# Earlier building of the convolution stationaries on the Vector engine, and high-part products issued ahead of the low parts in the FFN gate/up loop

A Trainium2 kernel in raw Bass, reviewed for correctness before it was run.

## The reference

~~~python
import math
import jax, jax.numpy as jnp
from jax import lax
import numpy as np
D_MODEL = 1024
BATCH = 1
SEQ = 256
DEPTH = 2
D_FF = 2816
N_NORMS = 6
EPS = 1e-6
HEAD_DIM = 64
CONV_CH = 512
CONV_K = 31
SWA_HQ = 8
SWA_HKV = 2
SWA_G = SWA_HQ // SWA_HKV
WINDOW = 128
BLK = 128
FOX_H = 16
AB_IN = 2 * CONV_CH + SWA_HQ * HEAD_DIM + 2 * SWA_HKV * HEAD_DIM
AB_OUT = CONV_CH + SWA_HQ * HEAD_DIM
FOX_IN = 3 * FOX_H * HEAD_DIM + FOX_H
FOX_OUT = FOX_H * HEAD_DIM
NEG = -1e30
def _rmsnorm(x, g):
    xf = x.astype(jnp.float32)
    y = xf * lax.rsqrt(jnp.mean(xf * xf, axis=-1, keepdims=True) + EPS)
    return (y * g.astype(jnp.float32)).astype(x.dtype)
def _swiglu(x, wg, wu, wd):
    return (jax.nn.silu(x @ wg) * (x @ wu)) @ wd
def _alibi_slopes(n):
    return jnp.asarray([2.0 ** (-8.0 * (i + 1) / n) for i in range(n)], dtype=jnp.float32)
def _conv_module(u, gate, w, b, ln_g, ln_b):
    a = u * jax.nn.sigmoid(gate)
    y = lax.conv_general_dilated(
        a, w.reshape(CONV_K, 1, CONV_CH).astype(a.dtype),
        window_strides=(1,), padding=[(CONV_K - 1, 0)],
        dimension_numbers=("NWC", "WIO", "NWC"),
        feature_group_count=CONV_CH) + b
    yf = y.astype(jnp.float32)
    mu = jnp.mean(yf, axis=-1, keepdims=True)
    var = jnp.mean(jnp.square(yf - mu), axis=-1, keepdims=True)
    yf = (yf - mu) * lax.rsqrt(var + EPS) * ln_g.astype(jnp.float32) + ln_b.astype(jnp.float32)
    return jax.nn.silu(yf).astype(u.dtype)
def _swa_sinks(q, k, v, sinks):
    b, s, _, dh = q.shape
    nb = s // BLK
    qb = q.reshape(b, nb, BLK, SWA_HKV, SWA_G, dh)
    kb = k.reshape(b, nb, BLK, SWA_HKV, dh)
    vb = v.reshape(b, nb, BLK, SWA_HKV, dh)
    pad = ((0, 0), (1, 0), (0, 0), (0, 0), (0, 0))
    kk = jnp.concatenate([jnp.pad(kb, pad)[:, :-1], kb], axis=2)
    vv = jnp.concatenate([jnp.pad(vb, pad)[:, :-1], vb], axis=2)
    sc = jnp.einsum("bnqhgd,bnkhd->bnhgqk", qb, kk).astype(jnp.float32) / math.sqrt(dh)
    t_loc = jnp.arange(BLK)[:, None]
    s_loc = jnp.arange(2 * BLK)[None, :]
    dist = t_loc + BLK - s_loc
    valid = (dist >= 0) & (dist < WINDOW)
    mask = valid[None] & ((jnp.arange(nb)[:, None, None] > 0) | (s_loc >= BLK)[None])
    slopes = _alibi_slopes(SWA_HQ).reshape(SWA_HKV, SWA_G)
    sc = sc - slopes[:, :, None, None] * dist.astype(jnp.float32)
    sc = jnp.where(mask[None, :, None, None], sc, NEG)
    sink = jnp.broadcast_to(sinks.astype(jnp.float32).reshape(SWA_HKV, SWA_G)[None, None, :, :, None, None],
                            sc.shape[:-1] + (1,))
    p = jax.nn.softmax(jnp.concatenate([sc, sink], axis=-1), axis=-1)[..., :-1]
    o = jnp.einsum("bnhgqk,bnkhd->bnqhgd", p.astype(v.dtype), vv)
    return o.reshape(b, s, SWA_HQ * dh)
def _fox_attention(q, k, v, zf, b_f):
    b, s, h, dh = q.shape
    nb = s // BLK
    qh = q.transpose(0, 2, 1, 3)
    kh = k.transpose(0, 2, 1, 3)
    vh = v.transpose(0, 2, 1, 3)
    logf = jax.nn.log_sigmoid(zf.astype(jnp.float32) + b_f.astype(jnp.float32))
    c = jnp.cumsum(logf.transpose(0, 2, 1), axis=-1)
    key_pos = jnp.arange(s)
    def one_block(i):
        start = i * BLK
        qs = lax.dynamic_slice_in_dim(qh, start, BLK, axis=2)
        cs = lax.dynamic_slice_in_dim(c, start, BLK, axis=2)
        sc = jnp.einsum("bhqd,bhkd->bhqk", qs, kh).astype(jnp.float32) / math.sqrt(dh)
        sc = sc + cs[..., :, None] - c[..., None, :]
        tpos = start + jnp.arange(BLK)
        sc = jnp.where(tpos[:, None] >= key_pos[None, :], sc, NEG)
        p = jax.nn.softmax(sc, axis=-1)
        return jnp.einsum("bhqk,bhkd->bhqd", p.astype(vh.dtype), vh)
    o = lax.map(one_block, jnp.arange(nb))
    return o.transpose(1, 0, 3, 2, 4).reshape(b, s, h * dh)
def _mixer_even(h, w_in, conv_w, conv_b, ln_g, ln_b, sinks, w_out):
    b, s, _ = h.shape
    z = h @ w_in
    o0 = CONV_CH
    o1 = o0 + CONV_CH
    o2 = o1 + SWA_HQ * HEAD_DIM
    o3 = o2 + SWA_HKV * HEAD_DIM
    u, gate = z[..., :o0], z[..., o0:o1]
    q = z[..., o1:o2].reshape(b, s, SWA_HQ, HEAD_DIM)
    k = z[..., o2:o3].reshape(b, s, SWA_HKV, HEAD_DIM)
    v = z[..., o3:].reshape(b, s, SWA_HKV, HEAD_DIM)
    a_out = _conv_module(u, gate, conv_w, conv_b, ln_g, ln_b)
    b_out = _swa_sinks(q, k, v, sinks)
    return jnp.concatenate([a_out, b_out], axis=-1) @ w_out
def _mixer_odd(h, w_in, b_f, w_out):
    b, s, _ = h.shape
    z = h @ w_in
    hd = FOX_H * HEAD_DIM
    q = z[..., :hd].reshape(b, s, FOX_H, HEAD_DIM)
    k = z[..., hd:2 * hd].reshape(b, s, FOX_H, HEAD_DIM)
    v = z[..., 2 * hd:3 * hd].reshape(b, s, FOX_H, HEAD_DIM)
    zf = z[..., 3 * hd:]
    return _fox_attention(q, k, v, zf, b_f) @ w_out
def first_inputs(seed: int = 0) -> dict:
    key = jax.random.key(seed)
    ks = jax.random.split(key, 16)
    n_even = (DEPTH + 1) // 2
    n_odd = DEPTH // 2
    f32 = jnp.float32
    nrm = lambda k, shp, fan: jax.random.normal(k, shp, f32) * fan ** -0.5
    return {
        "x": jax.random.normal(ks[0], (BATCH, SEQ, D_MODEL), f32),
        "norm_g": 1.0 + 0.05 * jax.random.normal(ks[1], (DEPTH, N_NORMS, D_MODEL), f32),
        "ffn_w_gate": nrm(ks[2], (DEPTH, 2, D_MODEL, D_FF), D_MODEL),
        "ffn_w_up": nrm(ks[3], (DEPTH, 2, D_MODEL, D_FF), D_MODEL),
        "ffn_w_down": nrm(ks[4], (DEPTH, 2, D_FF, D_MODEL), D_FF),
        "ab_w_in": nrm(ks[5], (n_even, D_MODEL, AB_IN), D_MODEL),
        "conv_w": nrm(ks[6], (n_even, CONV_K, CONV_CH), CONV_K),
        "conv_b": 0.02 * jax.random.normal(ks[7], (n_even, CONV_CH), f32),
        "conv_ln_g": 1.0 + 0.05 * jax.random.normal(ks[8], (n_even, CONV_CH), f32),
        "conv_ln_b": 0.02 * jax.random.normal(ks[9], (n_even, CONV_CH), f32),
        "swa_sinks": 0.5 * jax.random.normal(ks[10], (n_even, SWA_HQ), f32),
        "ab_w_out": nrm(ks[11], (n_even, AB_OUT, D_MODEL), AB_OUT),
        "fox_w_in": nrm(ks[12], (n_odd, D_MODEL, FOX_IN), D_MODEL),
        "fox_b_f": jax.random.uniform(ks[13], (n_odd, FOX_H), f32, 1.0, 6.0),
        "fox_w_out": nrm(ks[14], (n_odd, FOX_OUT, D_MODEL), FOX_OUT),
    }
def first_block(x, norm_g, ffn_w_gate, ffn_w_up, ffn_w_down, ab_w_in, conv_w, conv_b,
              conv_ln_g, conv_ln_b, swa_sinks, ab_w_out, fox_w_in, fox_b_f, fox_w_out):
    for l in range(DEPTH):
        g = norm_g[l]
        h = _swiglu(_rmsnorm(x, g[0]), ffn_w_gate[l, 0], ffn_w_up[l, 0], ffn_w_down[l, 0])
        x = x + 0.5 * _rmsnorm(h, g[1])
        h = _rmsnorm(x, g[2])
        if l % 2 == 0:
            i = l // 2
            h = _mixer_even(h, ab_w_in[i], conv_w[i], conv_b[i], conv_ln_g[i], conv_ln_b[i],
                            swa_sinks[i], ab_w_out[i])
        else:
            i = l // 2
            h = _mixer_odd(h, fox_w_in[i], fox_b_f[i], fox_w_out[i])
        x = x + _rmsnorm(h, g[3])
        h = _swiglu(_rmsnorm(x, g[4]), ffn_w_gate[l, 1], ffn_w_up[l, 1], ffn_w_down[l, 1])
        x = x + 0.5 * _rmsnorm(h, g[5])
    return x
CHUNK = 64
N_A_LAYERS = DEPTH // 2
N_B_LAYERS = DEPTH - N_A_LAYERS
A_HEADS = 8
A_DQK = D_MODEL // 16
A_DV = D_MODEL // 8
A_QK = A_HEADS * A_DQK
A_V = A_HEADS * A_DV
A_IN = 2 * A_QK + 2 * A_V + 2 * A_HEADS
B_HEADS = 16
B_DH = D_MODEL // B_HEADS
B_DIM = B_HEADS * B_DH
LEFT_CHUNKS = 8
BAND = (LEFT_CHUNKS + 1) * CHUNK
MAX_REL = 256
N_REL = 2 * MAX_REL + 1
D_FF_2 = -(-8 * D_MODEL // (3 * 256)) * 256
NEG_INIT = -1e30
def rmsnorm(x, g):
    x32 = x.astype(jnp.float32)
    y = x32 * lax.rsqrt(jnp.mean(x32 * x32, axis=-1, keepdims=True) + EPS) * g.astype(jnp.float32)
    return y.astype(x.dtype)
def swiglu(h, w_gate, w_up, w_down):
    return (jax.nn.silu(h @ w_gate) * (h @ w_up)) @ w_down
def mlstm_mixer(h, w_in, b_gate, g_head, w_out):
    B, S, _ = h.shape
    nc = S // CHUNK
    proj = h @ w_in
    q = proj[..., :A_QK].astype(jnp.float32).reshape(B, S, A_HEADS, A_DQK)
    k = proj[..., A_QK:2 * A_QK].astype(jnp.float32).reshape(B, S, A_HEADS, A_DQK) * (A_DQK ** -0.5)
    v = proj[..., 2 * A_QK:2 * A_QK + A_V].astype(jnp.float32).reshape(B, S, A_HEADS, A_DV)
    o_pre = proj[..., 2 * A_QK + A_V:2 * A_QK + 2 * A_V]
    gates = proj[..., 2 * A_QK + 2 * A_V:].astype(jnp.float32) + b_gate.astype(jnp.float32)
    i_log = gates[..., :A_HEADS]
    f_log = jax.nn.log_sigmoid(gates[..., A_HEADS:])
    def to_chunks(t):
        return t.reshape(B, nc, CHUNK, A_HEADS, -1).transpose(1, 0, 3, 2, 4)
    def gate_chunks(t):
        return t.reshape(B, nc, CHUNK, A_HEADS).transpose(1, 0, 3, 2)
    tri = jnp.tril(jnp.ones((CHUNK, CHUNK), dtype=bool))
    def step(carry, xs):
        C, n, m = carry
        qc, kc, vc, ic, fc = xs
        b = jnp.cumsum(fc, axis=-1)
        logD = b[..., :, None] - b[..., None, :] + ic[..., None, :]
        logD = jnp.where(tri, logD, -jnp.inf)
        inter = b + m[..., None]
        m_j = jnp.maximum(inter, jnp.max(logD, axis=-1))
        D = jnp.exp(logD - m_j[..., None])
        w_inter = jnp.exp(inter - m_j)
        s = jnp.einsum('bhld,bhsd->bhls', qc, kc) * D
        num = jnp.einsum('bhls,bhsv->bhlv', s, vc) + w_inter[..., None] * jnp.einsum('bhvd,bhld->bhlv', C, qc)
        den = jnp.sum(s, axis=-1) + w_inter * jnp.einsum('bhd,bhld->bhl', n, qc)
        h_out = num / jnp.maximum(jnp.abs(den), jnp.exp(-m_j))[..., None]
        bL = b[..., -1]
        a = bL[..., None] - b + ic
        m_new = jnp.maximum(bL + m, jnp.max(a, axis=-1))
        wa = jnp.exp(a - m_new[..., None])
        decay = jnp.exp(bL + m - m_new)
        C_new = decay[..., None, None] * C + jnp.einsum('bhs,bhsv,bhsd->bhvd', wa, vc, kc)
        n_new = decay[..., None] * n + jnp.einsum('bhs,bhsd->bhd', wa, kc)
        return (C_new, n_new, m_new), h_out
    init = (jnp.zeros((B, A_HEADS, A_DV, A_DQK), jnp.float32),
            jnp.zeros((B, A_HEADS, A_DQK), jnp.float32),
            jnp.full((B, A_HEADS), NEG_INIT, jnp.float32))
    _, hs = lax.scan(step, init, (to_chunks(q), to_chunks(k), to_chunks(v),
                                  gate_chunks(i_log), gate_chunks(f_log)))
    hs = hs.transpose(1, 0, 3, 2, 4).reshape(B, S, A_HEADS, A_DV)
    hs = hs * lax.rsqrt(jnp.mean(hs * hs, axis=-1, keepdims=True) + EPS)
    hs = hs.reshape(B, S, A_V) * g_head.astype(jnp.float32)
    hs = jax.nn.sigmoid(o_pre.astype(jnp.float32)) * hs
    return hs.astype(h.dtype) @ w_out
def chunked_relpos_attention(h, w_q, rel_table, w_o, k_sh, v_sh):
    B, S, _ = h.shape
    nc = S // CHUNK
    q = (h @ w_q).reshape(B, S, B_HEADS, B_DH) * (B_DH ** -0.5)
    q_chunks = q.reshape(B, nc, CHUNK, B_HEADS, B_DH).transpose(1, 0, 2, 3, 4)
    pad = ((0, 0), (LEFT_CHUNKS * CHUNK, 0), (0, 0), (0, 0))
    k_pad = jnp.pad(k_sh, pad)
    v_pad = jnp.pad(v_sh, pad)
    qi = jnp.arange(CHUNK)[:, None]
    kj = jnp.arange(BAND)[None, :]
    dist = LEFT_CHUNKS * CHUNK + qi - kj
    rel_idx = jnp.clip(dist, -MAX_REL, MAX_REL) + MAX_REL
    bias = rel_table.astype(jnp.float32)[:, rel_idx]
    def one_chunk(args):
        c, qc = args
        start = c * CHUNK
        kb = lax.dynamic_slice_in_dim(k_pad, start, BAND, axis=1)
        vb = lax.dynamic_slice_in_dim(v_pad, start, BAND, axis=1)
        s = jnp.einsum('bqhd,bkhd->bhqk', qc, kb).astype(jnp.float32) + bias
        valid = (start - LEFT_CHUNKS * CHUNK + jnp.arange(BAND)) >= 0
        s = jnp.where(valid, s, -jnp.inf)
        p = jax.nn.softmax(s, axis=-1)
        return jnp.einsum('bhqk,bkhd->bqhd', p.astype(vb.dtype), vb)
    out = lax.map(one_chunk, (jnp.arange(nc), q_chunks))
    out = out.transpose(1, 0, 2, 3, 4).reshape(B, S, B_DIM)
    return out @ w_o
def second_inputs(seed: int = 0) -> dict:
    key = jax.random.key(seed)
    ks = jax.random.split(key, 20)
    nrm = jax.random.normal
    f32 = jnp.float32
    x = nrm(ks[0], (BATCH, SEQ, D_MODEL), f32)
    a_w_in = nrm(ks[1], (N_A_LAYERS, D_MODEL, A_IN), f32) * D_MODEL ** -0.5
    a_b_gate = jnp.concatenate([0.1 * nrm(ks[2], (N_A_LAYERS, A_HEADS), f32),
                                3.0 + 0.5 * nrm(ks[3], (N_A_LAYERS, A_HEADS), f32)], axis=-1)
    a_g_head = 1.0 + 0.05 * nrm(ks[4], (N_A_LAYERS, A_V), f32)
    a_w_out = nrm(ks[5], (N_A_LAYERS, A_V, D_MODEL), f32) * A_V ** -0.5
    b_w_q = nrm(ks[6], (N_B_LAYERS, D_MODEL, B_DIM), f32) * D_MODEL ** -0.5
    b_rel_bias = 0.1 * nrm(ks[7], (N_B_LAYERS, B_HEADS, N_REL), f32)
    b_w_o = nrm(ks[8], (N_B_LAYERS, B_DIM, D_MODEL), f32) * B_DIM ** -0.5
    kv_norm_g = 1.0 + 0.05 * nrm(ks[9], (D_MODEL,), f32)
    w_kv = nrm(ks[10], (D_MODEL, 2 * B_DIM), f32) * D_MODEL ** -0.5
    norm_mix_g = 1.0 + 0.05 * nrm(ks[11], (DEPTH, D_MODEL), f32)
    norm_ffn_g = 1.0 + 0.05 * nrm(ks[12], (DEPTH, D_MODEL), f32)
    ffn_w_gate = nrm(ks[13], (DEPTH, D_MODEL, D_FF_2), f32) * D_MODEL ** -0.5
    ffn_w_up = nrm(ks[14], (DEPTH, D_MODEL, D_FF_2), f32) * D_MODEL ** -0.5
    ffn_w_down = nrm(ks[15], (DEPTH, D_FF_2, D_MODEL), f32) * D_FF_2 ** -0.5
    final_norm_g = 1.0 + 0.05 * nrm(ks[16], (D_MODEL,), f32)
    return {"x": x, "a_w_in": a_w_in, "a_b_gate": a_b_gate, "a_g_head": a_g_head,
            "a_w_out": a_w_out, "b_w_q": b_w_q, "b_rel_bias": b_rel_bias, "b_w_o": b_w_o,
            "kv_norm_g": kv_norm_g, "w_kv": w_kv, "norm_mix_g": norm_mix_g,
            "norm_ffn_g": norm_ffn_g, "ffn_w_gate": ffn_w_gate, "ffn_w_up": ffn_w_up,
            "ffn_w_down": ffn_w_down, "final_norm_g": final_norm_g}
def second_block(x, a_w_in, a_b_gate, a_g_head, a_w_out, b_w_q, b_rel_bias, b_w_o,
              kv_norm_g, w_kv, norm_mix_g, norm_ffn_g, ffn_w_gate, ffn_w_up,
              ffn_w_down, final_norm_g):
    B, S, _ = x.shape
    h = x
    k_sh = None
    v_sh = None
    for l in range(DEPTH):
        if l == N_A_LAYERS:
            kv = rmsnorm(h, kv_norm_g) @ w_kv
            k_sh = kv[..., :B_DIM].reshape(B, S, B_HEADS, B_DH)
            v_sh = kv[..., B_DIM:].reshape(B, S, B_HEADS, B_DH)
        hn = rmsnorm(h, norm_mix_g[l])
        if l < N_A_LAYERS:
            h = h + mlstm_mixer(hn, a_w_in[l], a_b_gate[l], a_g_head[l], a_w_out[l])
        else:
            j = l - N_A_LAYERS
            h = h + chunked_relpos_attention(hn, b_w_q[j], b_rel_bias[j], b_w_o[j], k_sh, v_sh)
        h = h + swiglu(rmsnorm(h, norm_ffn_g[l]), ffn_w_gate[l], ffn_w_up[l], ffn_w_down[l])
    return rmsnorm(h, final_norm_g)
def setup_inputs(seed=0):
    out = dict(first_inputs(seed))
    for name, value in second_inputs(seed + 1).items():
        if name != "x":
            out[name + "_2"] = value
    return out
def reference(
    x, norm_g, ffn_w_gate, ffn_w_up, ffn_w_down, ab_w_in, conv_w, conv_b, conv_ln_g, conv_ln_b,
    swa_sinks, ab_w_out, fox_w_in, fox_b_f, fox_w_out, a_w_in_2, a_b_gate_2, a_g_head_2,
    a_w_out_2, b_w_q_2, b_rel_bias_2, b_w_o_2, kv_norm_g_2, w_kv_2, norm_mix_g_2, norm_ffn_g_2,
    ffn_w_gate_2, ffn_w_up_2, ffn_w_down_2, final_norm_g_2,
):
    x = first_block(
        x, norm_g, ffn_w_gate, ffn_w_up, ffn_w_down, ab_w_in, conv_w, conv_b, conv_ln_g,
        conv_ln_b, swa_sinks, ab_w_out, fox_w_in, fox_b_f, fox_w_out,
    )
    return second_block(
        x, a_w_in_2, a_b_gate_2, a_g_head_2, a_w_out_2, b_w_q_2, b_rel_bias_2, b_w_o_2,
        kv_norm_g_2, w_kv_2, norm_mix_g_2, norm_ffn_g_2, ffn_w_gate_2, ffn_w_up_2, ffn_w_down_2,
        final_norm_g_2,
    )
_drawn_inputs = setup_inputs
def setup_inputs(seed=0):
    import zlib
    import numpy as np
    out = dict(_drawn_inputs(seed))
    spreads = {}
    factors = {'a_g_head_2': 4.106, 'b_rel_bias_2': 8.0, 'kv_norm_g_2': 5.711}
    for name, (base, spread) in spreads.items():
        noise = np.random.default_rng([zlib.crc32(name.encode()), seed]).standard_normal(out[name].shape)
        drawn = base * np.exp(spread * noise) if base else spread * noise
        out[name] = __import__('jax').numpy.asarray(drawn.astype(out[name].dtype))
    for name, factor in factors.items():
        out[name] = (out[name] * factor).astype(out[name].dtype)
    return out
~~~

## The kernel before

This version passed the check below.

Parts that the change does not touch are left out, as marked.

~~~python
import itertools
from contextlib import ExitStack
import concourse.bass as bass
from concourse import mybir
F32 = mybir.dt.float32
F32R = mybir.dt.float32r
BF16 = mybir.dt.bfloat16
ALU = mybir.AluOpType
ACT = mybir.ActivationFunctionType
AX_X = mybir.AxisListType.X
P = 128
S = 256
T = S // P
D = 1024
KB = D // P
FF = 2816
FC = 256
NC = FF // FC
PIECE = 2048
RING = 3
CH = 512
CB = CH // P
TAPS = 31
EPS = 1e-6
NEG = -1e30
DH = 64
N_REL = 513
TABLES = "natural_log_exp_and_others"
SILU_TABLES = "silu_and_others"
SIGMOID_TABLES = "sigmoid_and_others"
SWA, FOX, MLSTM, REL = range(4)
HEADS = {SWA: 8, FOX: 16, MLSTM: 8, REL: 16}
PAIRS = {m: n // 2 for m, n in HEADS.items()}
PAIR0 = {SWA: 0, FOX: 4, MLSTM: 12, REL: 16}
AUG0 = {FOX: 0, MLSTM: 8}
AHEAD = {SWA: 2, FOX: 2, MLSTM: 1, REL: 2}
EARLY = {FOX: "q1", MLSTM: "v1", REL: "q1"}
SEGMENTS = ((0, 0, 0), (P, 1, 0), (2 * P, 1, 1))
O_PAIR0 = {SWA: 0, FOX: 4, REL: 12}
O_BLOCK = {SWA: 4, FOX: 0, REL: 0}
GATES = {FOX: 0, MLSTM: 3}
LF_STEPS = 4
MAX_REL_1 = 256
N_CONST = 30
N_ONES = 5
PHASES = 4
TURNS = 8
PE_CB = 2
# ... lines 49 to 125 left out
def program(nc, A, out):
# ... lines 127 to 129 left out
    with ExitStack() as ctx:
        def sb(name, shape, dt=F32):
            return ctx.enter_context(nc.sbuf_tensor(name, shape, dt))
        def sem(name):
            return ctx.enter_context(nc.semaphore(name))
# ... lines 135 to 220 left out
        ps = ctx.enter_context(nc.psum_tensor("ps", [P, 8, 512], F32))
        y_bank = lambda t: ps[:, 2 * t:2 * t + 2, :]
        GU_BANKS = {0: (4, 6), 1: (5, 7)}
        GU_LAST, GU_LOOP = (4, 5), 4
        HT_BANK, R_BANK = 3, 2
# ... lines 226 to 308 left out
        IN_W = {SWA: A["ab_w_in"][0], FOX: A["fox_w_in"][0], MLSTM: A["a_w_in_2"][0]}
        OUT_W = {SWA: A["ab_w_out"][0], FOX: A["fox_w_out"][0], MLSTM: A["a_w_out_2"][0],
                 REL: A["b_w_o_2"][0]}
        IN_COL = {(SWA, "a"): 0, (SWA, "q"): 2 * CH, (SWA, "kv"): 3 * CH,
# ... lines 313 to 348 left out
        def _(sp):
            def piece(p, pairs, more=0):
# ... lines 351 to 353 left out
                for dst, src in pairs(raw[slot]):
                    sp.dma_start(dst, src).then_inc(raw_landed[slot], 16)
            def gate_up(wg, wu, c, half):
                def pairs(r):
# ... lines 358 to 422 left out
        def _(pool):
            def spread(v, n=P):
                return v.partition_broadcast(n)
            def gate_columns(m):
                pool.dma_start(zw[:, :, 0:16], rows(IN_W[m], 0, KB, IN_COL[m, "z"], 16)).then_inc(zw_landed, 16)
                bias = A["fox_b_f"][0] if m == FOX else A["a_b_gate_2"][0]
                pool.dma_start(z_bias[:, :], spread(bias)).then_inc(zw_landed, 16)
            n_const = 0
            def const(ins):
                nonlocal n_const
                n_const += 1
                ins.then_inc(consts_made, 1)
            def select(m, pattern, base, mult, fill, op=ALU.not_equal):
                pool.wait_ge(consts_made, n_const)
                const(nc.gpsimd.affine_select(out=m, in_=m, compare_op=op, fill=fill, base=base,
                                              pattern=pattern, channel_multiplier=mult))
# ... lines 439 to 467 left out
            for h in range(8):
                pool.wait_ge(consts_made, n_const)
                const(nc.gpsimd.tensor_scalar(alibi_b[:, h, :], dist[:, :], -2.0 ** -(h + 1), None, ALU.mult))
            select(alibi_b[:, :, 0:P], [[0, 8], [-1, P]], 0, 1, NEG, ALU.is_ge)
# ... lines 472 to 484 left out
            pool.dma_start(sinks[:, :], spread(A["swa_sinks"][0])).then_inc(small_landed, 16)
            pool.wait_ge(consts_made, N_CONST)
            late = A["conv_w"][0][:, (CB - PE_CB) * P:CH]
            for n in range(PHASES):
# ... lines 489 to 493 left out
            for u, s in enumerate(gained):
                if u + 2 < len(gained):
# ... lines 496 to 510 left out
                    if s["kind"] == "pre" and s["whole"]:
# ... lines 512 to 515 left out
                        for c in range(4):
                            for n in range(PHASES):
                                at = TAPS - 1 - n
                                pool.dma_start(a_phases[32 * n:32 * n + 32, :, c, at:at + S],
                                               a_in[32 * c:32 * c + 32, CB - PE_CB:CB, :]).then_inc(conv_spread, 16)
        @block.scalar
        def _(act):
# ... lines 523 to 530 left out
            def hi(p, more=0, more_landed=0):
                slot = p % RING
                act.wait_ge(raw_landed[slot], landed(p) + more_landed)
                if p >= RING or not isinstance(more, int):
                    act.wait_ge(piece_used, p - RING + 1 + more)
                nc.scalar.copy(w_hi[slot][:, :], raw[slot][:, :]).then_inc(hi_made, 1)
            hi_upto, hi_skip = next_splits(hi)
            def root(src, ln, dst, eps_tile, made):
# ... lines 539 to 615 left out
            def ffn(s):
                f, p = s["index"], s["piece"]
                def hidden_hi(src, dst):
                    nc.scalar.copy(dst[:, :, :], src).then_inc(ht_hi_made, 1)
                def chunk_(c, odd, more=0, more_landed=0, pieces=True, copy=False):
                    if copy:
                        act.wait_ge(piece_used, p + 4 + more)
                        nc.scalar.copy(gu_part, ps[:, GU_LOOP:GU_LOOP + 4, S:2 * S]).then_inc(gu_copied, 1)
                    act.wait_ge(gate_scaled, (NC - 1) * f + c)
                    nc.scalar.activation(sg[:, :, :], sg[:, :, :], ACT.Silu).then_inc(silu_made, 1)
# ... lines 626 to 653 left out
            def proj(s):
                m, form, what, b0 = s["mixer"], s["form"], s["what"], half_of(s)
                last = s["piece"] + s["n"] - 1
                if what == "a0":
                    act.wait_ge(conv_turned, 1)
                    nc.scalar.copy(conv_cols[:, :, :],
                                   ps[:, 7, 0:CB * (TAPS + 3)].rearrange("p (b n) -> p b n", b=CB))\
# ... lines 661 to 748 left out
            def values_hi(m, u):
                act.wait_ge(o_made, PAIR0[m] + u + 1)
                nc.scalar.copy(xt_hi[:, O_BLOCK[m] + u, :], ps[:, 6 + u % 2, 0:S]).then_inc(o_hi_made, 1)
            def mix(s):
                m = s["mixer"]
# ... lines 754 to 788 left out
                if m == SWA:
# ... lines 790 to 792 left out
                    for g, two in enumerate(twos):
# ... lines 794 to 798 left out
                        linked()
                        nc.scalar.copy(xt_hi[:, two, :], a_sq[:, two, :]).then_inc(conv_hi, 1)
                    nc.scalar.preload_act_table_set(TABLES)
            def pair_squares(u):
# ... lines 803 to 827 left out
            nc.scalar.preload_act_table_set(TABLES)
            act.wait_ge(consts_made, 4)
            hi_upto(0)
            for s in steps:
# ... lines 832 to 845 left out
        def _(dve):
# ... lines 847 to 854 left out
            def lo(p, more=0):
                slot = p % RING
                dve.wait_ge(hi_made, p + 1 + more)
                nc.vector.tensor_tensor(w_lo[slot][:, :], raw[slot][:, :], w_hi[slot][:, :].bitcast(F32),
                                        ALU.subtract).then_inc(lo_made, 1)
# ... lines 860 to 901 left out
            def turn(s, *groups):
                for g in groups:
# ... lines 904 to 906 left out
                    nc.vector.tensor_tensor(xt_lo[place], ps[:, bank, :].rearrange("p (k n) -> p k n", k=4),
                                            xt_hi[place].bitcast(F32), ALU.subtract).then_inc(xt_lo_made, 1)
            def norms(s):
                p, post = s["piece"], s["post"]
# ... lines 911 to 952 left out
            def ffn(s):
                f, p = s["index"], s["piece"]
                def hidden_lo(src, odd):
                    nc.vector.tensor_tensor(ht_lo[odd][:, :, :], src, ht_hi[odd][:, :, :].bitcast(F32),
                                            ALU.subtract).then_inc(ht_lo_made, 1)
                r_wide = r_row[:, :].rearrange("p (k n) -> p k n", k=1).to_broadcast([P, 2, S])
                def chunk_(c, odd, more=0, pieces=True, banks=None):
                    wide = lambda bank: ps[:, bank, :].rearrange("p (k n) -> p k n", k=2)
                    used = p + 4 + more if pieces else p + 3 * NC - 2
                    dve.wait_ge(piece_used, used)
                    if banks:
                        nc.vector.tensor_tensor(sg[:, :, :], wide(banks[0]), r_wide, ALU.mult)\
                            .then_inc(gate_scaled, 1)
                        dve.wait_ge(ht_lo_made, NC * f + c)
                        nc.vector.tensor_tensor(hid[:, :, :], wide(banks[1]), r_wide, ALU.mult)\
                            .then_inc(up_scaled, 1)
                    else:
                        summed = 2 * (NC - 3) * f + 2 * (c - 2)
                        dve.wait_ge(gu_copied, (NC - 3) * f + c - 1)
                        for n, dst in enumerate((sg, hid)):
                            if n == 1:
                                dve.wait_ge(ht_lo_made, NC * f + c)
                            two = slice(GU_LOOP + 2 * n, GU_LOOP + 2 * n + 2)
                            nc.vector.tensor_tensor(dst[:, :, :], ps[:, two, 0:S], gu_part[:, 2 * n:2 * n + 2, :],
                                                    ALU.add).then_inc(gu_summed, 1)
# ... lines 978 to 985 left out
                    nc.vector.tensor_tensor(hid[:, :, :], hid[:, :, :], sg[:, :, :], ALU.mult).then_inc(hid_made, 1)
                    if pieces:
                        lo(p + 7, more)
                    dve.wait_ge(ht_hi_made, NC * f + c + 1)
                    hidden_lo(hid[:, :, :], odd)
                    if pieces:
                        lo(p + 8, more)
                for t in range(T):
                    dve.wait_ge(silu_made, (NC + 1) * f + t + 1)
                    nc.vector.scalar_tensor_tensor(out=hid[:, t, :], in0=ps[:, GU_BANKS[0][t], FC:2 * FC],
                                                   scalar=rstd[:, t:t + 1], in1=sg[:, t, :],
                                                   op0=ALU.mult, op1=ALU.mult).then_inc(hid_made, 1)
                for t in range(T):
                    ins = nc.vector.tensor_scalar(r_diag[:, t, :], ident[:, :], rstd[:, t:t + 1], None, ALU.mult)
                ins.then_inc(r_diag_made, 1)
                lo(p + 3)
                lo(p + 4)
                dve.wait_ge(ht_hi_made, NC * f + 1)
                hidden_lo(ps[:, HT_BANK, :].rearrange("p (k n) -> p k n", k=2), 0)
                lo(p + 5)
                dve.wait_ge(r_row_made, f + 1)
                chunk_(1, 1, banks=GU_BANKS[1])
                with dve.Fori(2, NC - 1, 2) as c:
                    chunk_(c, 0, 3 * (c - 1))
                    chunk_(c + 1, 1, 3 * c)
                chunk_(NC - 1, 0, pieces=False, banks=GU_LAST)
                end = p + 3 * NC
                lo_skip(end)
                lo_upto(end)
            def taps(first, last):
                for j in range(first, last):
                    for b in range(CB - PE_CB):
                        if j == 0:
                            ins = nc.vector.tensor_scalar(acc[:, b, :], a_pad[:, b, 0:S], conv_cols[:, b, 0:1],
                                                          conv_cols[:, b, TAPS:TAPS + 1], ALU.mult, ALU.add)
                        else:
                            dve.wait_ge(conv_made, 2 * j + b - 1)
                            ins = nc.vector.scalar_tensor_tensor(
                                out=acc[:, b, :], in0=a_pad[:, b, j:j + S], scalar=conv_cols[:, b, j:j + 1],
                                in1=acc[:, b, :], op0=ALU.mult, op1=ALU.add)
                        ins.then_inc(conv_made, 1)
            def proj(s):
                m, form, what = s["mixer"], s["form"], s["what"]
                last = s["piece"] + s["n"] - 1
                after = steps[steps.index(s) + 1]
                if after["kind"] == "again":
                    lo_upto(last + RING - 2)
                    turn(after, 0, 1)
                    lo_upto(last + RING - 1)
                    turn(after, 2, 3)
                if what == EARLY.get(m):
                    lo_upto(last)
                    for u in range(AHEAD[m]):
                        tops(m, u)
                lo_upto(last + RING - (after["kind"] != "proj"))
                if what == "a0":
                    dve.wait_ge(consts_made, N_CONST)
                    dve.wait_ge(by_32_made, 1)
                    dve.wait_ge(conv_turned, 1)
                    n = 4 * PE_CB * TURNS
                    nc.vector.tensor_tensor(conv_stand, ps[:, 7, S:S + n].unsqueeze(2).to_broadcast([P, n, 32]),
                                            by_32[:, :].unsqueeze(1).to_broadcast([P, n, 32]), ALU.mult)\
                        .then_inc(conv_stands, 1)
                if what[0] == "a":
                    group = int(what[1])
                    dve.wait_ge(proj_read, s["chunk"] + 1)
                    two = slice(2 * group, 2 * group + 2)
                    gated_a = a_in[:, two, :] if group else a_pad[:, :, TAPS - 1:]
                    nc.vector.tensor_tensor(gated_a, a_in[:, two, :], a_gate[:, two, :], ALU.mult).then_inc(a_made, 1)
                    dve.wait_ge(a_made, 1)
                    dve.wait_ge(conv_ready, 1)
                    taps(*((0, 14), (14, TAPS))[group])
                if form == "gates":
                    base = LF_STEPS * (m == MLSTM)
                    dve.wait_ge(proj_read, s["chunk"] + 1)
                    dve.wait_ge(zw_landed, 32 * (1 + (m == MLSTM)))
                    for t in range(T):
                        ins = nc.vector.tensor_tensor(z[:, t, :], z[:, t, :], z_bias[:, :], ALU.add)
                    ins.then_inc(lf_step, 1)
                    dve.wait_ge(lf_step, base + 1)
                    nc.vector.scalar_tensor_tensor(out=z_neg[:, :, :], in0=z[:, :, :], scalar=-1.0, in1=z[:, :, :],
                                                   op0=ALU.mult, op1=ALU.min).then_inc(lf_step, 1)
                    n_f, f0 = (16, 0) if m == FOX else (8, 8)
                    lf_rows, ig_rows = (v[:, :, :].rearrange("p t (e r) -> p t e r", e=2) for v in (lf, ig))
                    by_pair = lambda v, c0, n: v[:, :, c0:c0 + n].rearrange("p t (j e) -> p t e j", e=2)
                    if m == MLSTM:
                        for part in range(3):
                            ins = nc.vector.tensor_copy(ig_rows[:, :, :, 8 * part:8 * part + 4], by_pair(z, 0, 8))
                        for sign in range(2):
                            ins = nc.vector.memset(lf_rows[:, :, :, 24 * sign:24 * sign + 8], 0.0)
                        ins.then_inc(lf_step, 1)
                    dve.wait_ge(act_step, n_z_ln[m == MLSTM])
                    if m == MLSTM:
                        dve.wait_ge(lf_step, base + 3)
                    for t in range(T):
                        ins = nc.vector.scalar_tensor_tensor(
                            out=lf_rows[:, t, :, 24:24 + n_f // 2], in0=by_pair(z, f0, n_f)[:, t], scalar=0.0,
                            in1=by_pair(z_ln, f0, n_f)[:, t], op0=ALU.min, op1=ALU.subtract)
                    ins.then_inc(lf_step, 1)
                    dve.wait_ge(lf_step, base + 3 + (m == MLSTM))
                    nc.vector.tensor_scalar(lf_rows[:, :, :, 0:8], lf_rows[:, :, :, 24:32], -1.0, None, ALU.mult)\
                        .then_inc(lf_step, 1)
                    dve.wait_ge(lf_step, base + 4 + (m == MLSTM))
                    for sign in range(2):
                        for part in range(1, 3):
                            at = 24 * sign + 8 * part
                            ins = nc.vector.tensor_copy(lf_rows[:, :, :, at:at + 8],
                                                        lf_rows[:, :, :, 24 * sign:24 * sign + 8])
# ... lines 1094 to 1128 left out
            def tops(m, u):
# ... lines 1130 to 1132 left out
                if m == REL:
# ... lines 1134 to 1137 left out
                    for e in range(2):
                        for q in range(T):
                            cols = slice(P * q, P * q + P * (q + 1))
                            bias = mx[:, 2 * u + e, P - 1::-1] if q == 0 else mx[:, 2 * u + e, ::-1]
                            ins = nc.vector.tensor_tensor_reduce(
# ... lines 1143 to 1149 left out
                if m == SWA:
                    ins = nc.vector.scalar_tensor_tensor(
                        out=ntop[:, h:h + 2, :], in0=top[:, h:h + 2, :], scalar=-1.0,
                        in1=neg_sinks[:, u, :].unsqueeze(2).to_broadcast([P, 2, T]), op0=ALU.mult, op1=ALU.min)
                else:
                    ins = nc.vector.tensor_scalar(ntop[:, h:h + 2, :], top[:, h:h + 2, :], -1.0, None, ALU.mult)
# ... lines 1156 to 1158 left out
            def values_lo(m, u):
                dve.wait_ge(o_hi_made, O_PAIR0[m] + u + 1)
                kb = O_BLOCK[m] + u
                nc.vector.tensor_tensor(xt_lo[:, kb, :], ps[:, 6 + u % 2, 0:S], xt_hi[:, kb, :].bitcast(F32),
                                        ALU.subtract).then_inc(o_lo_made, 1)
            def hs(u):
# ... lines 1165 to 1266 left out
            def conv_scale():
                dve.wait_ge(conv_rstd, 1)
                for g, two in enumerate(twos):
                    dve.wait_ge(centered, g + 1)
                    nc.vector.tensor_tensor(a_in[:, two, :], a_in[:, two, :],
                                            a_gate[:, 1:2, :].to_broadcast([P, 2, S]), ALU.mult)\
                        .then_inc(conv_normed, 1)
            def conv_end():
                for g, two in enumerate(twos):
                    dve.wait_ge(conv_hi, g + 1)
                    nc.vector.tensor_tensor(xt_lo[:, two, :], a_sq[:, two, :], xt_hi[:, two, :].bitcast(F32),
                                            ALU.subtract).then_inc(conv_lo, 1)
            def row_masks():
                dve.wait_ge(consts_made, 2)
                half = ident[:, :].rearrange("p (e r) -> p e r", e=2)[:, :, 0:48]
                link(nc.vector.reduce_sum(head_pick[:, :, :], half.rearrange("p e (x c) -> p e c x", c=8), AX_X))
# ... lines 1283 to 1289 left out
                linked()
                nc.vector.reduce_sum(by_32[:, :], ident[:, :].rearrange("p (g c) -> p c g", g=4), AX_X)\
                    .then_inc(by_32_made, 1)
            row_masks()
            for s in steps:
                k = s["kind"]
                if k in ("pre", "final"):
                    if k == "pre" and s["stat"] == 1:
                        dve.wait_ge(consts_made, N_CONST)
                        dve.wait_ge(small_landed, 16 * 9)
                        nc.vector.tensor_scalar(neg_sinks[:, :, :], sinks[:, :].rearrange("p (e u) -> p u e", e=2),
# ... lines 1301 to 1310 left out
                elif k == "out":
                    lo_upto(s["piece"] + 4)
        @block.tensor
        def _(pe):
            def three(o, xh, xl, wh, wl, start, stop, stands="x"):
                for n, (a, b) in enumerate(((xh, wh), (xl, wh), (xh, wl))):
                    if stands == "w":
                        a, b = b, a
                    ins = nc.tensor.matmul(o, a, b, start=start and n == 0, stop=stop and n == 2)
                return ins
            def threes(group, stands="x"):
                for n, (hi_lo_a, hi_lo_b) in enumerate(((0, 0), (1, 0), (0, 1))):
                    for o, xh, xl, wh, wl, start, stop in group:
                        a, b = (xh, xl)[hi_lo_a], (wh, wl)[hi_lo_b]
                        if stands == "w":
                            a, b = b, a
                        ins = nc.tensor.matmul(o, a, b, start=start and n == 0, stop=stop and n == 2)
                return ins
            def split(p, more=0):
                pe.wait_ge(lo_made, p + 1 + more)
            def x_blocks(kb, t):
                place = (slice(None), kb, slice(t * P, (t + 1) * P))
                return xt_hi[place], xt_lo[place]
            def turn(s, *groups):
                for g in groups:
# ... lines 1336 to 1340 left out
                    for k in range(4):
                        c0 = (4 * half + k) * P
                        ins = nc.tensor.transpose(ps[:, bank, k * P:(k + 1) * P], xn[:, t, c0:c0 + P],
                                                  ident[:, :])
                    ins.then_inc(turned, 1)
            def half_product(o, p, half, t, ends=(0, KB - 1), part=range(4)):
                w = [v[p % RING] for v in (w_hi, w_lo)]
                for k in part:
                    kb = 4 * half + k
                    cols = slice(512 * k, 512 * (k + 1))
                    ins = three(o, *x_blocks(kb, t), w[0][:, cols], w[1][:, cols], kb == ends[0], kb == ends[1])
                return ins
            def first_product(s, banks, tile0):
                p, pre = s["piece"], steps[steps.index(s) - 1]
                turn_at = 4 * s["after_turn"]
                for g in range(4):
                    t, half = g // 2, g % 2
                    o, q = ps[:, banks[t], :], p + half
                    wh, wl = (v[q % RING] for v in (w_hi, w_lo))
                    def blocks(part, w, start=False, stop=False):
                        for k in range(4):
                            ins = nc.tensor.matmul(o, x_blocks(4 * half + k, t)[part], w[:, 512 * k:512 * (k + 1)],
                                                   start=start and k == 0, stop=stop and k == 3)
                        return ins
                    pe.wait_ge(xt_hi_made, turn_at + g + 1)
                    if t == 0:
                        pe.wait_ge(hi_made, q + 1)
                    blocks(0, wh, start=half == 0)
                    if g in (0, 2):
                        turn(pre, g + 1)
                    if t == 0:
                        split(q)
                    blocks(0, wl)
                    if g == 1:
                        turn(pre, 2)
                    pe.wait_ge(xt_lo_made, turn_at + g + 1)
                    ins = blocks(1, wh, stop=half == 1)
                    if t == 1:
                        ins.then_inc(piece_used, 1)
                    elif half == 1 and tile0:
                        ins.then_inc(gu_tile0, 1)
            def ffn(s):
                f, p = s["index"], s["piece"]
                def gate_up(q, more=0, banks=None, between=lambda: None):
                    for half in range(2):
                        slot = (q + half) % RING
                        split(q + half, more)
                        for k in range(4):
                            kb = 4 * half + k
                            col = [slice(512 * k + b * P, 512 * k + (b + 1) * P) for b in range(4)]
                            if banks:
                                ins = threes([(ps[:, banks[b // 2], (b % 2) * S:(b % 2 + 1) * S],
                                               xt_hi[:, kb, :], xt_lo[:, kb, :], w_hi[slot][:, col[b]],
                                               w_lo[slot][:, col[b]], (kb, b % 2) == (0, 0),
                                               (kb, b % 2) == (KB - 1, 1)) for b in (0, 2, 1, 3)], stands="w")
                                continue
                            for b in range(4):
                                nc.tensor.matmul(ps[:, GU_LOOP + b, :], w_hi[slot][:, col[b]], xt[:, kb, :],
                                                 start=kb == 0, stop=False)
                            for b in range(4):
                                ins = nc.tensor.matmul(ps[:, GU_LOOP + b, 0:S], w_lo[slot][:, col[b]],
                                                       xt_hi[:, kb, :], start=False, stop=kb == KB - 1)
                        ins.then_inc(piece_used, 1)
                        if half == 0:
                            between()
                def down_block(q, k, t, odd, start=False, stop=False):
                    h = (slice(None), k, slice(t * P, (t + 1) * P))
                    col = [slice(k * D + n * 512, k * D + (n + 1) * 512) for n in range(2)]
                    return threes([(ps[:, 2 * t + n, :], ht_hi[odd][h], ht_lo[odd][h], w_hi[q % RING][:, col[n]],
                                    w_lo[q % RING][:, col[n]], start and k == 0, stop and k == 1)
                                   for n in range(2)])
                def down(chunk, q, odd, more=0, start=False):
                    pe.wait_ge(ht_lo_made, f * NC + chunk + 1)
                    split(q, more)
                    for k in range(2):
                        for t in range(T):
                            ins = down_block(q, k, t, odd, start)
                    ins.then_inc(piece_used, 1)
                def step(c, q, odd, more=0):
                    pe.wait_ge(up_scaled, (NC - 1) * f + c - 1)
                    gate_up(q, more)
                    down(c - 1, q + 2, 1 - odd, more)
                def rows_between():
                    pe.wait_ge(hid_made, (NC + 1) * f + T)
                    for k in range(2):
                        for t in range(T):
                            ins = nc.tensor.transpose(ps[:, HT_BANK, k * S + t * P:k * S + (t + 1) * P],
                                                      hid[:, t, k * P:(k + 1) * P], ident[:, :])
                    ins.then_inc(ht_turned, 1)
                    pe.wait_ge(r_diag_made, f + 1)
                    for t in range(T):
                        ins = nc.tensor.matmul(ps[:, R_BANK, t * P:(t + 1) * P], ones[:, :], r_diag[:, t, :],
                                               start=True, stop=True)
                    ins.then_inc(r_row_turned, 1)
                if f == 0:
                    pe.wait_ge(consts_made, N_ONES)
                first_product(s, GU_BANKS[0], True)
                gate_up(p + 2, banks=GU_BANKS[1], between=rows_between)
                pe.wait_ge(r_row_made, f + 1)
                down(0, p + 4, 0, start=True)
                with pe.Fori(2, NC - 1, 2) as c:
                    step(c, p + 5, 0, 3 * (c - 2))
                    step(c + 1, p + 5, 1, 3 * (c - 1))
                q = p + 3 * NC - 2
                pe.wait_ge(up_scaled, (NC - 1) * f + NC - 2)
                gate_up(q - 2, banks=GU_LAST)
                pe.wait_ge(ht_lo_made, f * NC + NC - 1)
                split(q)
                down_block(q, 0, 0, 1)
                down_block(q, 1, 0, 1)
                down_block(q, 0, 1, 1)
                pe.wait_ge(ht_lo_made, f * NC + NC)
                split(q + 1)
                down_block(q + 1, 0, 0, 0)
                down_block(q + 1, 1, 0, 0, stop=True).then_inc(y_tile0, 1)
# ... lines 1456 to 1458 left out
            def z_by_token(m, b0):
                pe.wait_ge(by_32_made, 1)
                pe.wait_ge(z_rows_made, 1 + (m == MLSTM))
                for t in range(T):
                    ins = nc.tensor.matmul(ps[:, b0 + 1, 16 * t:16 * t + 16], z_rows[:, t * P:(t + 1) * P],
                                           by_32[:, 0:16], start=True, stop=True)
                ins.then_inc(gates_made, 1)
            def proj(s):
# ... lines 1467 to 1469 left out
                if what == "v0":
                    first_product(s, (b0, b0 + 1), False)
                    return
                n = steps.index(s)
                after, twice = steps[n + 1], steps[n - 1]["kind"] == "again"
                pe.wait_ge(xt_lo_made, 4 * (s["after_turn"] + 1) - 2 * twice)
                if what == "a0":
                    pe.wait_ge(small_landed, 16 * 9)
                    for b in range(CB):
                        ins = nc.tensor.transpose(ps[:, 7, b * (TAPS + 3):(b + 1) * (TAPS + 3)],
                                                  conv_rows[:, b * P:(b + 1) * P], ident[0:TAPS + 3, 0:TAPS + 3])
                    for g in range(4 * PE_CB):
                        ins = nc.tensor.matmul(ps[:, 7, S + TURNS * g:S + TURNS * g + TURNS],
                                               conv_phases[:, P * g:P * (g + 1)], ident[0:TURNS, 0:TURNS],
                                               start=True, stop=True)
                    ins.then_inc(conv_turned, 1)
                if what == "a1":
                    pe.wait_ge(conv_ready, 1)
                    pe.wait_ge(conv_stands, 1)
                if form == "gates":
                    pe.wait_ge(consts_made, N_CONST)
                    pe.wait_ge(zw_landed, 32 * (1 + (m == MLSTM)))
                    for n, (first, xs) in enumerate(itertools.product((0, 4), (xt_hi, xt_lo))):
                        for g in range(4):
                            ins = nc.tensor.matmul(ps[32 * g:32 * g + 32, b0, 0:S], zw[:, first + g, :],
                                                   xs[:, first + g, :].bitcast(F32), start=n == 0, stop=n == 3)
                    ins.then_inc(gates_made, 1)
                elif form == "sums":
                    pe.wait_ge(lf_made, 1 + (m == MLSTM))
                    last = m != MLSTM
                    for t in range(T):
                        o = ps[:, b0, t * P:(t + 1) * P]
                        ins = nc.tensor.matmul(o, lf[:, t, :], upper[:, :], start=True, stop=last and t == 0)
                        if t == 1:
                            ins = nc.tensor.matmul(o, lf[:, 0, :], ones[:, :], start=False, stop=last)
                        if m == MLSTM:
                            ins = nc.tensor.matmul(o, ig[:, t, :], ident[:, :], start=False, stop=True)
                    ins.then_inc(gates_made, 1)
                elif form == "both":
                    split(p)
                    slot = p % RING
                    wh, wl = (w[slot][:, :].rearrange("p (k n) -> p k n", k=KB) for w in (w_hi, w_lo))
                    for kb in range(KB):
                        ends = (kb == 0, kb == KB - 1)
                        three(ps[:, b0, 0:S], xt_hi[:, kb, :], xt_lo[:, kb, :], wh[:, kb, 0:P], wl[:, kb, 0:P],
                              *ends, stands="w")
                        for t in range(T):
# ... lines 1517 to 1560 left out
            def scores(m, u):
# ... lines 1562 to 1575 left out
                rows = [slice(64 * e, 64 * e + 64) for e in range(2)]
                def products(q, k, banks, start, stop):
                    for c, qt, key in SEGMENTS:
                        for e in range(2):
# ... lines 1580 to 1585 left out
                if m == MLSTM:
                    products(aug_h[u % 2], aug_k, 0, False, True).then_inc(scores_made, 1)
                    if u >= 1:
                        pe.wait_ge(prob_normed, n)
                    products(qs[:, u, :], kt[:, kb, :], 2, True, True).then_inc(qk_made, 1)
                    return
                ins = products(qs[:, u, :], kt[:, kb, :], bank0, m == REL, m != FOX)
# ... lines 1593 to 1631 left out
            def mix(s):
                m = s["mixer"]
                U = PAIRS[m]
# ... lines 1635 to 1639 left out
                for k in range(U):
# ... lines 1641 to 1646 left out
                    if m == SWA and k == 1:
                        pe.wait_ge(conv_made, 2 * TAPS + PE_CB)
                        over_channels(acc, 7).then_inc(mean_made, 1)
                    turn_probs(s, k)
# ... lines 1651 to 1689 left out
            def out_(s):
# ... lines 1691 to 1699 left out
                for t, n in ((0, 0), (0, 1), (1, 0), (1, 1)):
# ... lines 1701 to 1710 left out
                    elif n == 1:
                        ins.then_inc(y_tile0, 1)
            pe.wait_ge(consts_made, 2)
            for s in steps:
                k = s["kind"]
# ... lines 1716 to 1724 left out
                elif k == "mix":
                    pe.wait_ge(consts_made, N_CONST)
                    mix(s)
                elif k == "out":
                    out_(s)
_INS = ["x", "norm_g", "ffn_w_gate", "ffn_w_up", "ffn_w_down", "ab_w_in", "conv_w", "conv_b",
# ... lines 1731 to 1734 left out
def kernel(**inputs):
# ... lines 1736 to 1740 left out
    for name in _INS:
        a = _np.ascontiguousarray(inputs[name])
        arrays[f"in_{name}_dram"] = a
        args[name] = nc.dram_tensor(f"in_{name}_dram", a.shape, mybir.dt.from_np(a.dtype),
                                    kind="ExternalInput").ap()
    out = nc.dram_tensor("out_0_dram", (1, S, D), F32, kind="ExternalOutput").ap()
# ... lines 1747 to 1750 left out
~~~

## The change

The change removes two waits from the critical path. In the FFN loop, `gate_up` starts a half's `w_hi` products once the Scalar engine has made the high part, and waits for `lo_made` only before the `w_lo` products. In the first convolution projection, the Vector engine builds `conv_stand` as soon as the tensor engine has turned the taps. It no longer waits behind the weight splits for later pieces, so `a1` should find `conv_stands` already raised.

~~~diff
--- before.py
+++ after.py
@@ -1027,8 +1027,16 @@
             def proj(s):
                 m, form, what = s["mixer"], s["form"], s["what"]
                 last = s["piece"] + s["n"] - 1
                 after = steps[steps.index(s) + 1]
+                if what == "a0":
+                    dve.wait_ge(consts_made, N_CONST)
+                    dve.wait_ge(by_32_made, 1)
+                    dve.wait_ge(conv_turned, 1)
+                    n = 4 * PE_CB * TURNS
+                    nc.vector.tensor_tensor(conv_stand, ps[:, 7, S:S + n].unsqueeze(2).to_broadcast([P, n, 32]),
+                                            by_32[:, :].unsqueeze(1).to_broadcast([P, n, 32]), ALU.mult)\
+                        .then_inc(conv_stands, 1)
                 if after["kind"] == "again":
                     lo_upto(last + RING - 2)
                     turn(after, 0, 1)
                     lo_upto(last + RING - 1)
@@ -1037,16 +1045,8 @@
                     lo_upto(last)
                     for u in range(AHEAD[m]):
                         tops(m, u)
                 lo_upto(last + RING - (after["kind"] != "proj"))
-                if what == "a0":
-                    dve.wait_ge(consts_made, N_CONST)
-                    dve.wait_ge(by_32_made, 1)
-                    dve.wait_ge(conv_turned, 1)
-                    n = 4 * PE_CB * TURNS
-                    nc.vector.tensor_tensor(conv_stand, ps[:, 7, S:S + n].unsqueeze(2).to_broadcast([P, n, 32]),
-                                            by_32[:, :].unsqueeze(1).to_broadcast([P, n, 32]), ALU.mult)\
-                        .then_inc(conv_stands, 1)
                 if what[0] == "a":
                     group = int(what[1])
                     dve.wait_ge(proj_read, s["chunk"] + 1)
                     two = slice(2 * group, 2 * group + 2)
@@ -1383,9 +1383,12 @@
                 f, p = s["index"], s["piece"]
                 def gate_up(q, more=0, banks=None, between=lambda: None):
                     for half in range(2):
                         slot = (q + half) % RING
-                        split(q + half, more)
+                        if banks:
+                            split(q + half, more)
+                        else:
+                            pe.wait_ge(hi_made, q + half + 1 + more)
                         for k in range(4):
                             kb = 4 * half + k
                             col = [slice(512 * k + b * P, 512 * k + (b + 1) * P) for b in range(4)]
                             if banks:
@@ -1396,11 +1399,15 @@
                                 continue
                             for b in range(4):
                                 nc.tensor.matmul(ps[:, GU_LOOP + b, :], w_hi[slot][:, col[b]], xt[:, kb, :],
                                                  start=kb == 0, stop=False)
-                            for b in range(4):
-                                ins = nc.tensor.matmul(ps[:, GU_LOOP + b, 0:S], w_lo[slot][:, col[b]],
-                                                       xt_hi[:, kb, :], start=False, stop=kb == KB - 1)
+                        if not banks:
+                            split(q + half, more)
+                            for k, b in itertools.product(range(4), range(4)):
+                                kb = 4 * half + k
+                                col = slice(512 * k + b * P, 512 * k + (b + 1) * P)
+                                ins = nc.tensor.matmul(ps[:, GU_LOOP + b, 0:S], w_lo[slot][:, col], xt_hi[:, kb, :],
+                                                       start=False, stop=kb == KB - 1)
                         ins.then_inc(piece_used, 1)
                         if half == 0:
                             between()
                 def down_block(q, k, t, odd, start=False, stop=False):
~~~

## The check

The check is the build for the chip, then a run in the instruction-level simulator with its race detector on. The run must end, and the outputs must be finite and agree with the reference within bounds. The ways it can end:

A. it passes
B. a data race: two accesses to the same memory (SBUF, PSUM or DRAM) that nothing orders, a PSUM bank conflict among them
C. a semaphore race: a wait that different increments can meet, or an increment or clear that is not ordered with a wait and can change what the wait sees
D. deadlock or hang: instructions wait on each other for ever, whether the build finds the cycle, the simulator stops, or the run times out
E. NaN or inf turns up in an output or on the way
F. wrong values: finite, but they differ from the reference by more than the check allows
G. a read of memory that was never written or still holds another tile's data, or an access out of bounds
H. the build refuses the kernel: no space, an operand or instruction that the hardware rules do not allow, or a check of the builder such as low-precision accumulation
I. the chip stops the program with an error

## The review, before the run

**FFN loop, `gate_up` without `banks`**
- Waits: `pe.wait_ge(hi_made, q + half + 1 + more)` uses the same piece number as `split`, and `lo(p)` already waits on `hi_made` at `p + 1`. Each piece raises `hi_made` once, on one engine. Safe.
- `w_hi[slot]` reuse: `hi(p)` waits `piece_used` at `p - RING + 1`. `piece_used` still rides on the last `w_lo` matmul, after `split`. So neither `w_hi` nor `w_lo` can be overwritten early. Safe.
- Banks 4–7: the earlier start might have lost an order that `lo_made` gave. For chunk c the first piece is p+3c-1, whose low part belongs to chunk c-2's work, so that wait never protected chunk c-1's PSUM reads. `pe.wait_ge(up_scaled, (NC - 1) * f + c - 1)` protects them and stays in `step`. The Vector reads follow `gu_copied`, so the Scalar read is covered too.
- Accumulation: `start=kb == 0` clears each of four separate banks once. The `w_lo` products of kb 0–3 follow the `w_hi` products of kb 0–3, and the same holds for 4–7. The stop is still on kb 7. Only fp32 summation order changes.
- Python: `col` is rebound from list to slice only after the k loop, and `ins` is set on both paths. Safe.

**Moved `conv_stand`: deadlock**
- The Vector engine now blocks on `conv_turned` before its `lo_upto`. The tensor engine raises `conv_turned` before it needs any of a0's low parts.
- Its earlier needs are `xt_lo_made` and `small_landed` at 144. The first comes from earlier Vector work; the second was already awaited at `s["stat"] == 1`.
- `again` appears to belong to the REL path, so a0 should not delay such a turn. No cycle found.
- `conv_stand` is a view whose backing is not shown. Its 64 × 32 = 2048 columns could share an idle FFN or norm buffer. The tensor engine's own waits before `conv_turned` put earlier uses behind it. Low risk.

**Moved `conv_stand`: PSUM bank 7. This deserves the least trust.**
- The tensor engine writes two things into bank 7 and signals both with one `conv_turned`: the turned taps in columns 0–135 and the phase columns 256–319.
- The Scalar engine waits `act.wait_ge(conv_turned, 1)` and copies `ps[:, 7, 0:CB * (TAPS + 3)]`.
- The Vector engine waits the same value and reads `ps[:, 7, S:S + n]` with n = 64.
- Both read all 128 partitions of one bank, in disjoint columns.

Before the change, `lo_upto(last + RING - ...)` came first. With a projection next, it includes `lo(last + 3)`, which waits for `hi_made` at last + 4. That high part needs a0's last piece used, and the Scalar engine would issue it after its `conv_cols` copy. The wait therefore ordered the Scalar read before the Vector read, although nothing says so.

After the change that chain is gone. The Vector waits are `consts_made`, `by_32_made` and `conv_turned`; none follows the Scalar copy. `dve.wait_ge(conv_ready, 1)` comes later, before the taps. In the other direction, the Scalar copy does not wait on `conv_stands`. The two reads are released by the same increment and nothing orders them.

The Trainium skill's PSUM page says two different engines on one bank and 32-partition quadrant collide even when both only read, and even in disjoint columns. Disjoint columns therefore do not excuse this pair. The repair is `dve.wait_ge(conv_ready, 1)` before `conv_stand`, if that semaphore rides on the copy, or separate banks.

The later overwrite is safe, because a1 waits both `conv_ready` and `conv_stands`. The doubt that remains is whether the race detector counts two reads as a bank conflict.

**Numerics and initialisation**: same operands and same coverage; nothing new is read before it is written.

A 37%, B 53%, C 2%, D 3%, E 1%, F 2%, G 1%, H 1%, I 0%.

Forecast: B.

## The result

The version failed with a data race.

~~~text
PsumBankConflict: PSUM bank conflict (core 0): Activation READ(ps) and the earlier DVE READ(ps) both use PSUM bank 7, partitions 0-31, and nothing orders them: the earlier instruction is DVE instruction #130 and engine Activation is only synchronized with DVE instructions through #127. Two engines may not access one 2048-byte PSUM bank within the same 32-partition quadrant at the same time, reads included and whether or not their bytes overlap (here partitions 0-127 on DVE and 0-127 on Activation): the bank is one single-ported RAM per partition and the hardware does not arbitrate. On trn2 the NEFF runs to completion and NRT reports TRAINIUM_NC_ERROR_TYPE_PSUM_COLLISION (NRT_EXEC_COMPLETED_WITH_ERR, code 1004), a colliding read can return corrupted data and a colliding Activation or DVE write is mostly dropped; measured for every pairing of a PE write, an Activation read or write and a DVE read or write in one block, clean across quadrants and across banks. Order the two with a semaphore wait, or put them on different banks. (neuron-cc's scheduler fences such pairs, in a pass concourse does not run; Tile serializes the accesses to each PSUM bank.)
Prior Instruction I-2620 : DVE TensorTensor wait:S[conv_turned]>=1 out=[dt.float32@vt_set:[[2048, 128], [1, 2048]]] in=[dt.float32@ps_set+3840:[[4096, 128], [1, 64], [0, 32]], dt.float32@by_32_set:[[32, 128], [0, 64], [1, 32]]] op=AluOpType.mult  update:S[conv_stands]++1
Current Instruction I-973 : ACT TensorCopy wait:S[conv_turned]>=1 out=[dt.float32@conv_cols_set:[[136, 128], [1, 136]]] in=[dt.float32@ps_set+3584:[[4096, 128], [1, 136]]]  update:S[conv_ready]++1
~~~

## The repair

A later version passed the same check. Against the failing version:

~~~diff
--- before.py
+++ after.py
@@ -1025,19 +1025,19 @@
                                 in1=acc[:, b, :], op0=ALU.mult, op1=ALU.add)
                         ins.then_inc(conv_made, 1)
             def proj(s):
                 m, form, what = s["mixer"], s["form"], s["what"]
                 last = s["piece"] + s["n"] - 1
                 after = steps[steps.index(s) + 1]
                 if what == "a0":
                     dve.wait_ge(consts_made, N_CONST)
                     dve.wait_ge(by_32_made, 1)
-                    dve.wait_ge(conv_turned, 1)
+                    dve.wait_ge(conv_ready, 1)
                     n = 4 * PE_CB * TURNS
                     nc.vector.tensor_tensor(conv_stand, ps[:, 7, S:S + n].unsqueeze(2).to_broadcast([P, n, 32]),
                                             by_32[:, :].unsqueeze(1).to_broadcast([P, n, 32]), ALU.mult)\
                         .then_inc(conv_stands, 1)
                 if after["kind"] == "again":
                     lo_upto(last + RING - 2)
                     turn(after, 0, 1)
                     lo_upto(last + RING - 1)
                     turn(after, 2, 3)
~~~

## Why

**The fault.** Bank 7 of `ps` holds two results in a0. The tensor engine turns the taps into columns 0–135, writes the phase columns from `S` = 256, and announces both with one `ins.then_inc(conv_turned, 1)`. Two engines then read that bank.

- The Scalar engine, after `act.wait_ge(conv_turned, 1)`, copies `ps[:, 7, 0:CB * (TAPS + 3)]`. `CB` is 4 and `TAPS + 3` is 34, so it reads 136 columns.
- The Vector engine, after `dve.wait_ge(conv_turned, 1)`, reads `ps[:, 7, S:S + n]` with n = 4 × 2 × 8 = 64.

The message shows the same two accesses. `ps_set+3584` is 7 × 512, the start of bank 7, with 136 elements. `ps_set+3840` is 256 columns further on, with 64 elements each repeated 32 times. Both cover all 128 partitions.

The same increment releases both reads. In the failing version the other waits of the moved block are `consts_made` and `by_32_made`, and neither follows the Scalar copy. The Scalar copy waits only on `conv_turned`, not on `conv_stands`. In the simulator the Vector read came first. When the copy arrived, the Scalar engine was known to be ordered only after Vector instruction #127, while the read was #130. The opposite arrival order would have left the pair just as unordered.

**Why the earlier version passed.** The same block stood after `lo_upto(last + RING - (after["kind"] != "proj"))`. If a projection follows, this reaches `lo(last + 3)`, which waits for `hi_made` at `last + 4`. The matching `hi(last + 3)` waits for `piece_used` at `last + 1`, so it belongs after a0's products.

If the Scalar engine issues that split after the copy that opens its `proj`, a late `hi_made` proves the copy finished. The order was a by-product of the weight splits. Moving the block above `lo_upto` removed it. The bodies of `next_splits` and the rest of the Scalar `proj` are left out, so this exact path is inferred. That some order existed follows from the earlier pass.

**The repair.** One line changes: `dve.wait_ge(conv_turned, 1)` becomes `dve.wait_ge(conv_ready, 1)`. The message shows that the Scalar copy itself carries `S[conv_ready]++1`, so the Vector read now starts only after the copy is complete. The tensor engine's results are still covered, because the copy waited for `conv_turned`.

This is a real cure: the two reads can no longer overlap, and the checker is not merely quieted. `conv_stand` is still built ahead of the later splits, though after one short copy. The later `dve.wait_ge(conv_ready, 1)` before the taps stays and is now redundant.

**What has nothing to do with it.** The `gate_up` change, with its `hi_made` wait and the separate `w_lo` loop, is untouched by the repair and is part of the version that passed. The `conv_stand` arithmetic is also unchanged.

**Not settled.** The message stops at the first conflict. It does not identify #127, and it does not say whether the two reads would meet in the same cycle on a chip.

## On a chip

Yes, it could do harm: the Trainium skill's PSUM page reports that a Scalar read and a Vector read overlapping on one bank and quadrant raise `PSUM_COLLISION` (status 1004) even at disjoint columns, and that colliding readers mostly get wrong data, less of it for smaller footprints. Here that could corrupt `conv_cols` or `conv_stand`, which hold the convolution's weights. Whether these two reads would overlap in time was not run on a chip, though one increment releases both.

## The review in hindsight

The review named the fault, the pair of instructions and the letter. The deciding step was to list what the moved block still waits on and to find that "none follows the Scalar copy", then to check the other direction: "the Scalar copy does not wait on `conv_stands`". It also proposed, with piece numbers, which bypassed wait had carried the order, and it did not accept disjoint columns as an excuse.

Its repair, `dve.wait_ge(conv_ready, 1)` before `conv_stand`, is the one that passed. It rightly made this conditional on the semaphore riding on the copy, since that line is left out; the tool message later showed `update:S[conv_ready]++1` on it.

Two small points remain. It left "whether the race detector counts two reads as a bank conflict" open and gave 37% to a pass, although the PSUM page it cited treats read against read as a collision. It also stated the old chain more firmly than the printed code allows: "the Scalar engine would issue it after its `conv_cols` copy" rests on lines not shown.

Its clearance of the `gate_up` change agrees with the later pass, which kept that change.

## What to carry to other kernels

When an instruction moves earlier on its engine, list every wait it used to stand behind and ask which other engine's work each wait had proved finished; an order that came only from a wait the instruction now runs ahead of disappears with the move. For PSUM, check each pair of engines by bank and 32-partition quadrant, reads against reads and disjoint columns included. An increment that releases two engines does not order them with each other; where their accesses can conflict, check that one waits for something that proves the other's access complete, such as a semaphore that this access itself raises on completion, or that they use different banks or 32-partition quadrants.
